# Interleaving the expert-table U and V passes of the dense PEER stage, with recycled activation slots

A Trainium2 kernel in Tile, reviewed for correctness before it was run.

## The reference

~~~python
import math
import jax, jax.numpy as jnp
from jax import lax
import numpy as np
D_MODEL = 1024
BATCH = 1
SEQ = 512
DEPTH = 1
RMS_EPS = 1e-6
NEG_INF = -1e30
S5_WIDTH = D_MODEL // 2
S5_GROUP = 16
S5_GROUPS = S5_WIDTH // S5_GROUP
S5_STATE = 64
N_Q_HEADS = 16
N_KV_HEADS = 4
HEAD_DIM = 64
Q_PER_KV = N_Q_HEADS // N_KV_HEADS
WINDOW = 128
ATTN_BLOCK = 128
N_BUCKETS = 32
MAX_DISTANCE = 128
PEER_HEADS = 8
PEER_KEY_DIM = 128
N_SUB_KEYS = 128
N_EXPERTS = N_SUB_KEYS * N_SUB_KEYS
PEER_TOPK = 16
PEER_TOKEN_BLOCK = 128
Q_WIDTH = N_Q_HEADS * HEAD_DIM
KV_WIDTH = N_KV_HEADS * HEAD_DIM
GATE_WIDTH = 2 * D_MODEL
IN_WIDTH = S5_WIDTH + Q_WIDTH + 2 * KV_WIDTH + GATE_WIDTH
kernel_name = "hybrid_s5_swa_peer_block"
def rms_norm(x, g):
    xf = x.astype(jnp.float32)
    r = lax.rsqrt(jnp.mean(xf * xf, axis=-1, keepdims=True) + RMS_EPS)
    return (xf * r).astype(x.dtype) * g
def _complex_scan_combine(c1, c2):
    a1r, a1i, b1r, b1i = c1
    a2r, a2i, b2r, b2i = c2
    ar = a2r * a1r - a2i * a1i
    ai = a2r * a1i + a2i * a1r
    br = a2r * b1r - a2i * b1i + b2r
    bi = a2r * b1i + a2i * b1r + b2i
    return (ar, ai, br, bi)
def s5_mixer(u, lam_re, lam_im, log_step, b_re, b_im, c_re, c_im, d_skip, w_glu):
    bsz, seq, _ = u.shape
    f32 = jnp.float32
    uf = u.astype(f32).reshape(bsz, seq, S5_GROUPS, S5_GROUP)
    lr, li = lam_re.astype(f32), lam_im.astype(f32)
    step = jnp.exp(log_step.astype(f32))[:, None]
    mag = jnp.exp(lr * step)
    abar_re = mag * jnp.cos(li * step)
    abar_im = mag * jnp.sin(li * step)
    den = lr * lr + li * li
    nr, ni = abar_re - 1.0, abar_im
    coef_re = ((nr * lr + ni * li) / den)[..., None]
    coef_im = ((ni * lr - nr * li) / den)[..., None]
    br, bi = b_re.astype(f32), b_im.astype(f32)
    bbar_re = coef_re * br - coef_im * bi
    bbar_im = coef_re * bi + coef_im * br
    bu_re = jnp.einsum('blgc,gpc->blgp', uf, bbar_re)
    bu_im = jnp.einsum('blgc,gpc->blgp', uf, bbar_im)
    a_re = jnp.broadcast_to(abar_re, bu_re.shape)
    a_im = jnp.broadcast_to(abar_im, bu_im.shape)
    _, _, h_re, h_im = lax.associative_scan(
        _complex_scan_combine, (a_re, a_im, bu_re, bu_im), axis=1)
    y = (jnp.einsum('blgp,gcp->blgc', h_re, c_re.astype(f32))
         - jnp.einsum('blgp,gcp->blgc', h_im, c_im.astype(f32))
         + d_skip.astype(f32) * uf)
    y = jax.nn.gelu(y.reshape(bsz, seq, S5_WIDTH), approximate=False).astype(u.dtype)
    ab = y @ w_glu
    a, b = jnp.split(ab, 2, axis=-1)
    return a * jax.nn.sigmoid(b)
def t5_bucket(dist):
    max_exact = N_BUCKETS // 2
    d_f = jnp.maximum(dist, 1).astype(jnp.float32)
    large = max_exact + (jnp.log(d_f / max_exact) / math.log(MAX_DISTANCE / max_exact)
                         * (N_BUCKETS - max_exact)).astype(jnp.int32)
    large = jnp.minimum(large, N_BUCKETS - 1)
    return jnp.where(dist < max_exact, dist, large)
def sliding_window_attention(q, k, v, q_norm_g, k_norm_g, rel_bias_table, sinks):
    bsz, seq, _ = q.shape
    nb = seq // ATTN_BLOCK
    q = rms_norm(q.reshape(bsz, seq, N_KV_HEADS, Q_PER_KV, HEAD_DIM), q_norm_g)
    k = rms_norm(k.reshape(bsz, seq, N_KV_HEADS, HEAD_DIM), k_norm_g)
    v = v.reshape(bsz, seq, N_KV_HEADS, HEAD_DIM)
    qb = q.reshape(bsz, nb, ATTN_BLOCK, N_KV_HEADS, Q_PER_KV, HEAD_DIM)
    def band(t):
        pad = jnp.pad(t, ((0, 0), (ATTN_BLOCK, 0), (0, 0), (0, 0)))
        prev = pad[:, :seq].reshape(bsz, nb, ATTN_BLOCK, N_KV_HEADS, HEAD_DIM)
        cur = t.reshape(bsz, nb, ATTN_BLOCK, N_KV_HEADS, HEAD_DIM)
        return jnp.concatenate([prev, cur], axis=2)
    kb, vb = band(k), band(v)
    scale = HEAD_DIM ** -0.5
    scores = jnp.einsum('bnqkgd,bnskd->bnkgqs', qb, kb).astype(jnp.float32) * scale
    qi = jnp.arange(ATTN_BLOCK)[:, None]
    si = jnp.arange(2 * ATTN_BLOCK)[None, :]
    dist = ATTN_BLOCK + qi - si
    band_ok = (dist >= 0) & (dist < WINDOW)
    bias = rel_bias_table.astype(jnp.float32)[t5_bucket(jnp.maximum(dist, 0))]
    bias = bias.transpose(2, 0, 1).reshape(N_KV_HEADS, Q_PER_KV, ATTN_BLOCK, 2 * ATTN_BLOCK)
    blk = jnp.arange(nb)[:, None, None]
    key_ok = (blk - 1) * ATTN_BLOCK + si[None] >= 0
    valid = (band_ok[None] & key_ok)[None, :, None, None]
    scores = jnp.where(valid, scores + bias, NEG_INF)
    sink = sinks.astype(jnp.float32).reshape(1, 1, N_KV_HEADS, Q_PER_KV, 1, 1)
    m = jnp.maximum(jnp.max(scores, axis=-1, keepdims=True), sink)
    p = jnp.exp(scores - m)
    p = p / (jnp.sum(p, axis=-1, keepdims=True) + jnp.exp(sink - m))
    out = jnp.einsum('bnkgqs,bnskd->bnqkgd', p.astype(vb.dtype), vb)
    return out.reshape(bsz, seq, Q_WIDTH)
def peer_mixer(xn, w_query, sub_keys, u_tab, v_tab):
    bsz, seq, d = xn.shape
    t = bsz * seq
    xt = xn.reshape(t, d)
    q = (xt @ w_query).reshape(t, PEER_HEADS, 2, PEER_KEY_DIM // 2)
    s = jnp.einsum('thkd,hknd->thkn', q, sub_keys).astype(jnp.float32)
    vals, idx = lax.top_k(s, PEER_TOPK)
    cand = (vals[:, :, 0, :, None] + vals[:, :, 1, None, :]).reshape(t, PEER_HEADS, PEER_TOPK * PEER_TOPK)
    best, pos = lax.top_k(cand, PEER_TOPK)
    i1 = jnp.take_along_axis(idx[:, :, 0], pos // PEER_TOPK, axis=-1)
    i2 = jnp.take_along_axis(idx[:, :, 1], pos % PEER_TOPK, axis=-1)
    expert = (i1 * N_SUB_KEYS + i2).reshape(t, PEER_HEADS * PEER_TOPK)
    gate = jax.nn.softmax(best, axis=-1).reshape(t, PEER_HEADS * PEER_TOPK)
    def block_fn(args):
        xb, eb, gb = args
        a = jnp.einsum('cd,ced->ce', xb, u_tab[eb]).astype(jnp.float32)
        w = (gb * jax.nn.gelu(a, approximate=False)).astype(xb.dtype)
        return jnp.einsum('ce,ced->cd', w, v_tab[eb])
    nblk = t // PEER_TOKEN_BLOCK
    out = lax.map(block_fn, (xt.reshape(nblk, PEER_TOKEN_BLOCK, d),
                             expert.reshape(nblk, PEER_TOKEN_BLOCK, -1),
                             gate.reshape(nblk, PEER_TOKEN_BLOCK, -1)))
    return out.reshape(bsz, seq, d)
def setup_inputs(seed: int = 0) -> dict:
    key = jax.random.key(seed)
    ks = jax.random.split(key, 26)
    f32 = jnp.float32
    L, D, G, P, C = DEPTH, D_MODEL, S5_GROUPS, S5_STATE, S5_GROUP
    nrm = lambda k, shape, s: jax.random.normal(k, shape, f32) * s
    inp = {}
    inp['x'] = nrm(ks[0], (BATCH, SEQ, D), 1.0)
    inp['ln1_g'] = 1.0 + nrm(ks[1], (L, D), 0.02)
    inp['w_in'] = nrm(ks[2], (L, D, IN_WIDTH), D ** -0.5)
    inp['b_gate'] = nrm(ks[3], (L, GATE_WIDTH), 0.02)
    inp['s5_lambda_re'] = -0.5 + nrm(ks[4], (L, G, P), 0.01)
    inp['s5_lambda_im'] = jnp.pi * jnp.arange(P, dtype=f32) + nrm(ks[5], (L, G, P), 0.01)
    inp['s5_log_step'] = jax.random.uniform(ks[6], (L, G), f32, math.log(1e-3), math.log(1e-1))
    inp['s5_b_re'] = nrm(ks[7], (L, G, P, C), (2 * C) ** -0.5)
    inp['s5_b_im'] = nrm(ks[8], (L, G, P, C), (2 * C) ** -0.5)
    inp['s5_c_re'] = nrm(ks[9], (L, G, C, P), P ** -0.5)
    inp['s5_c_im'] = nrm(ks[10], (L, G, C, P), P ** -0.5)
    inp['s5_d'] = nrm(ks[11], (L, G, C), 1.0)
    inp['s5_w_glu'] = nrm(ks[12], (L, S5_WIDTH, 2 * S5_WIDTH), S5_WIDTH ** -0.5)
    inp['w_s5_branch'] = nrm(ks[13], (L, S5_WIDTH, D), S5_WIDTH ** -0.5)
    inp['q_norm_g'] = 1.0 + nrm(ks[14], (L, HEAD_DIM), 0.02)
    inp['k_norm_g'] = 1.0 + nrm(ks[15], (L, HEAD_DIM), 0.02)
    inp['rel_bias_table'] = nrm(ks[16], (N_BUCKETS, N_Q_HEADS), 0.1)
    inp['attn_sinks'] = nrm(ks[17], (L, N_Q_HEADS), 0.5)
    inp['w_attn_branch'] = nrm(ks[18], (L, Q_WIDTH, D), Q_WIDTH ** -0.5)
    inp['w_out'] = nrm(ks[19], (L, D, D), D ** -0.5)
    inp['ln2_g'] = 1.0 + nrm(ks[20], (L, D), 0.02)
    inp['peer_w_query'] = nrm(ks[21], (L, D, PEER_HEADS * PEER_KEY_DIM), D ** -0.5)
    inp['peer_sub_keys'] = nrm(ks[22], (L, PEER_HEADS, 2, N_SUB_KEYS, PEER_KEY_DIM // 2), (PEER_KEY_DIM // 2) ** -0.5)
    inp['peer_u'] = nrm(ks[23], (L, N_EXPERTS, D), D ** -0.5)
    inp['peer_v'] = nrm(ks[24], (L, N_EXPERTS, D), D ** -0.5)
    return inp
def reference(x, ln1_g, w_in, b_gate, s5_lambda_re, s5_lambda_im, s5_log_step,
              s5_b_re, s5_b_im, s5_c_re, s5_c_im, s5_d, s5_w_glu, w_s5_branch,
              q_norm_g, k_norm_g, rel_bias_table, attn_sinks, w_attn_branch, w_out,
              ln2_g, peer_w_query, peer_sub_keys, peer_u, peer_v):
    splits = [S5_WIDTH, S5_WIDTH + Q_WIDTH, S5_WIDTH + Q_WIDTH + KV_WIDTH,
              S5_WIDTH + Q_WIDTH + 2 * KV_WIDTH]
    h = x
    for layer in range(DEPTH):
        xn = rms_norm(h, ln1_g[layer])
        proj = xn @ w_in[layer]
        u_s5, q, k, v, gate_logits = jnp.split(proj, splits, axis=-1)
        gates = jax.nn.sigmoid(gate_logits + b_gate[layer])
        g_s5, g_attn = jnp.split(gates, 2, axis=-1)
        y_s5 = s5_mixer(u_s5, s5_lambda_re[layer], s5_lambda_im[layer], s5_log_step[layer],
                        s5_b_re[layer], s5_b_im[layer], s5_c_re[layer], s5_c_im[layer],
                        s5_d[layer], s5_w_glu[layer]) @ w_s5_branch[layer]
        y_attn = sliding_window_attention(q, k, v, q_norm_g[layer], k_norm_g[layer],
                                          rel_bias_table, attn_sinks[layer]) @ w_attn_branch[layer]
        h = h + (g_s5 * y_s5 + g_attn * y_attn) @ w_out[layer]
        xn2 = rms_norm(h, ln2_g[layer])
        h = h + peer_mixer(xn2, peer_w_query[layer], peer_sub_keys[layer],
                           peer_u[layer], peer_v[layer])
    return h
_drawn_inputs = setup_inputs
def setup_inputs(seed=0):
    import zlib
    import numpy as np
    out = dict(_drawn_inputs(seed))
    spreads = {}
    factors = {'ln1_g': 8.0,
     'b_gate': 8.0,
     's5_lambda_re': 8.0,
     's5_lambda_im': 3.413,
     's5_log_step': 3.449,
     's5_b_re': 4.704,
     's5_b_im': 4.792,
     's5_c_re': 4.737,
     's5_c_im': 4.688,
     'q_norm_g': 8.0,
     'k_norm_g': 8.0,
     'rel_bias_table': 6.806,
     'attn_sinks': 8.0,
     'ln2_g': 8.0,
     'peer_w_query': 3.824,
     'peer_sub_keys': 3.831,
     'peer_u': 4.241,
     'peer_v': 3.823}
    for name, (base, spread) in spreads.items():
        noise = np.random.default_rng([zlib.crc32(name.encode()), seed]).standard_normal(out[name].shape)
        drawn = base * np.exp(spread * noise) if base else spread * noise
        out[name] = __import__('jax').numpy.asarray(drawn.astype(out[name].dtype))
    for name, factor in factors.items():
        out[name] = (out[name] * factor).astype(out[name].dtype)
    return out
~~~

## The kernel before

This version passed the check below.

Parts that the change does not touch are left out, as marked.

~~~python
import math
from contextlib import ExitStack
import numpy as np
import concourse.bass as bass
import concourse.tile as tile
from concourse import mybir
from concourse.masks import make_identity
F32 = mybir.dt.float32
F32R = mybir.dt.float32r
F16 = mybir.dt.float16
I32 = mybir.dt.int32
U32 = mybir.dt.uint32
AF = mybir.ActivationFunctionType
ALU = mybir.AluOpType
AX = mybir.AxisListType
T = 512
D = 1024
NT = T // 128
KD = D // 128
EPS = 1e-6
NEG = -1e30
def r32(ap):
    return ap.bitcast(F32)
def run_some(gen, credit, add):
    credit += add
    while credit > 0:
        c = next(gen, None)
        if c is None:
            return 0.0
        credit -= c
    return credit
def weave(main, total, other, cost):
    credit = 0.0
    for c in main:
        yield c
        credit += c * cost / total
        while credit > 0:
            c2 = next(other, None)
            if c2 is None:
                credit = -1e9
                break
# ... lines 42 to 44 left out
class Builder:
    RATE_A, RATE_S, RATE_V, RATE_G = 2.0, 1.2, 1.28, 6.0
    G0, S5C, G1, RATE_Q = 0, 70.0, 8.0, 3.0
    DEEP = 3
    AHEAD = 3
    NT0, NT1, KEY = 2, 2, 3
    ROWS = 2
    LAG = 1
    RATE_H, RATE_T, END = 5.5, 6.0, 2
    POOL_U, POOL_R = 2, (0,)
    RES, WB, SOLO = (15, 7), (3, 3), 2.0
# ... lines 56 to 60 left out
    def nm(self, s):
        self.n += 1
        return f"{s}_{self.n}"
    def split(self, hi, lo, src, half=False):
        if half:
            self.nc.scalar.activation(hi, src, AF.Copy, scale=0.5)
            self.nc.vector.scalar_tensor_tensor(lo, src, 0.5, r32(hi), op0=ALU.mult, op1=ALU.subtract)
        else:
            self.nc.scalar.copy(hi, src)
            self.nc.vector.tensor_sub(lo, src, r32(hi))
# ... lines 71 to 75 left out
    def rsqrt(self, pool, ms, n, newton=1):
        nc = self.nc
        s = pool.tile([128, n], F32, tag="rs_s", name=self.nm("rs_s"))
        y = pool.tile([128, n], F32, tag="rs_y", name=self.nm("rs_y"))
        t = pool.tile([128, n], F32, tag="rs_t", name=self.nm("rs_t"))
        nc.scalar.sqrt(s, ms)
        nc.vector.reciprocal(y, s)
        for _ in range(newton):
# ... lines 84 to 86 left out
            nc.vector.tensor_mul(y, y, t)
        return y
    def unit(self, *loads):
        nc = self.nc
        raw = self.wb.tile([128, D], F32, tag="raw", name=self.nm("raw"), bufs=self.WB[0])
        for view, src in loads:
            nc.sync.dma_start(out=view(raw), in_=src)
        self.units += 1
        return self.unit_split(raw, self.units >= 0 and self.units % self.POOL_U in self.POOL_R)
    def unit_split(self, raw, pool_lo=False):
        hi = self.wb.tile([128, D], F32R, tag="hi", name=self.nm("hi"), bufs=self.WB[1])
        lo = self.wb.tile([128, D], F32R, tag="lo", name=self.nm("lo"), bufs=self.WB[1])
        self.nc.scalar.copy(hi, raw)
        (self.nc.gpsimd if pool_lo else self.nc.vector).tensor_sub(lo, raw, r32(hi))
        return hi, lo
    def unit_cols(self, w, c0, cols):
        n = D // cols
        src = w[:, c0:c0 + cols].rearrange("(k p) c -> p k c", p=128)
        view = lambda t: t.rearrange("p (k c) -> p k c", c=cols)
        assert src.shape[1] == n
        return [view(t) for t in self.unit((view, src))]
    def norm(self, pool, xts):
        nc = self.nc
        n = len(xts)
        ss = pool.tile([128, n], F32, tag="n_ss", name=self.nm("n_ss"))
        for i, xt in enumerate(xts):
            sq = pool.tile([128, D], F32, tag=f"n_sq{i % 2}", name=self.nm("n_sq"), bufs=1)
            if i % 2:
                nc.vector.scalar_tensor_tensor(sq, xt, 1.0, xt, op0=ALU.mult, op1=ALU.mult, accum_out=ss[:, i:i + 1])
            else:
                nc.scalar.activation(sq, xt, AF.Square, accum_out=ss[:, i:i + 1])
        nc.vector.tensor_scalar(ss, ss, 1.0 / D, EPS, op0=ALU.mult, op1=ALU.add)
        r = self.rsqrt(pool, ss, n)
        for i, xt in enumerate(xts):
            if i % 2:
                nc.scalar.activation(xt, xt, AF.Copy, scale=r[:, i:i + 1])
            else:
                nc.vector.tensor_scalar(xt, xt, r[:, i:i + 1], None, op0=ALU.mult)
    def norm_T(self, xts, gT, hi, lo, j0):
        nc = self.nc
        n = len(xts)
        cols = slice(j0 * 128, (j0 + n) * 128)
        for k in range(KD):
            ps = self.ptr.tile([128, n * 128], F32, tag="tr", name=self.nm("ntr"))
# ... lines 131 to 135 left out
    def rms_rows(self, pool, xts, r):
        nc = self.nc
        n = len(xts)
        ss = pool.tile([128, n], F32, name="x_ss")
        for j, xt in enumerate(xts):
            sq = pool.tile([128, D], F32, tag="x_sq", name=self.nm("x_sq"), bufs=2)
            if j % 2:
                nc.vector.scalar_tensor_tensor(sq, xt, 1.0, xt, op0=ALU.mult, op1=ALU.mult, accum_out=ss[:, j:j + 1])
            else:
                nc.scalar.activation(sq, xt, AF.Square, accum_out=ss[:, j:j + 1])
        nc.vector.tensor_scalar(ss, ss, 1.0 / D, EPS, op0=ALU.mult, op1=ALU.add)
        nc.vector.tensor_copy(r, self.rsqrt(pool, ss, n))
    def x_part(self, i, g1, xh, xl):
        nc = self.nc
        raw = self.wb.tile([128, 2, T], F32, tag="raw", name=self.nm("xraw"), bufs=self.WB[0])
        src = self.i["xT"][:, 2 * i:2 * i + 2, :]
        if i == 0:
            for c in range(2):
                nc.sync.dma_start(out=raw[:, c], in_=src[:, c])
        else:
            nc.sync.dma_start(out=raw, in_=src)
        def split(c):
            k = 2 * i + c
            g = g1[:, k:k + 1]
            nc.scalar.activation(xh[:, k, :], raw[:, c, :], AF.Copy, scale=g)
            nc.vector.scalar_tensor_tensor(xl[:, k, :], raw[:, c, :], g, r32(xh[:, k, :]), op0=ALU.mult, op1=ALU.subtract)
        return split
    def poly(self, p, r, coefs):
        nc = self.nc
# ... lines 165 to 167 left out
    def round_(self, out, x, scale):
# ... lines 169 to 172 left out
        nc.vector.tensor_scalar(out, out, -magic, None, op0=ALU.add)
    def reduce_(self, r, x, k, parts, tmp):
        nc = self.nc
        src = x
        for c in parts:
            nc.vector.scalar_tensor_tensor(r, k, -c, src, op0=ALU.mult, op1=ALU.add)
            src = r
    def exp_(self, pool, x, tag):
        nc = self.nc
        mk = lambda s, dt=F32: pool.tile([128, 16], dt, tag=f"x_{s}", name=self.nm(f"x_{s}"))
        out = pool.tile([128, 16], F32, tag=tag, name=self.nm(tag))
# ... lines 184 to 192 left out
        nc.vector.tensor_mul(out, p, ki.bitcast(F32))
        return out
    def sincos_(self, pool, x):
        nc = self.nc
        mk = lambda s: pool.tile([128, 16], F32, tag=f"sc_{s}", name=self.nm(f"sc_{s}"))
# ... lines 198 to 225 left out
        nc.vector.tensor_sub(cs, cs, t)
        return sn, cs
    def cmul(self, pool, outr, outi, ar, ai, br, bi, shape, tag, eng=None):
        eng = eng or self.nc.vector
        sl = tuple(slice(None) for _ in shape)
        t1 = pool.tile(shape, F32, tag=f"cm1{tag}", name=self.nm("cm1"))
        t2 = pool.tile(shape, F32, tag=f"cm2{tag}", name=self.nm("cm2"))
        t3 = pool.tile(shape, F32, tag=f"cm3{tag}", name=self.nm("cm3"))
        t4 = pool.tile(shape, F32, tag=f"cm4{tag}", name=self.nm("cm4"))
# ... lines 235 to 237 left out
        eng.tensor_mul(t4, ai, br)
        for o in (outr if isinstance(outr, list) else [(outr, sl)]):
            eng.tensor_sub(o[0], t1[o[1]], t2[o[1]])
        for o in (outi if isinstance(outi, list) else [(outi, sl)]):
            eng.tensor_add(o[0], t3[o[1]], t4[o[1]])
    def s5_params(self, P, tp, res):
        nc, I = self.nc, self.i
        t16 = lambda s: P.tile([128, 16], F32, name=self.nm(s))
# ... lines 246 to 249 left out
        b_re, b_im, c_re, c_im = (P.tile([128, 16, 16], F32, name=self.nm("bc")) for _ in range(4))
# ... lines 251 to 255 left out
        a1 = tp.tile([128, 16], F32, name="ang1")
# ... lines 257 to 314 left out
        co, si = (P.tile([128, 16, 128], F32, name=n) for n in ("co", "si"))
# ... lines 316 to 318 left out
        for zr, zi in turns:
            b = lambda a: a[:, :, None].to_broadcast([128, 16, m])
            step = 16 if m < 16 else 256 // m
            for g in range(0, 16, step):
                G = slice(g, g + step)
# ... lines 324 to 326 left out
        f_re = P.tile([128, 16, 5, 2, 16], F32, name="f_re")
        f_im = P.tile([128, 16, 5, 2, 16], F32, name="f_im")
        el = [P.tile([128, 16, 128], F32, name=f"el{i}") for i in range(2)]
        tt = P.tile([128, 16, 128], F32, name="tt")
        i4 = tp.tile([128, 32], F32, name="i4")
# ... lines 332 to 337 left out
        w_re = tp.tile([128, 8, 4, 2, 16], F32, name="w_re")
        w_im = tp.tile([128, 8, 4, 2, 16], F32, name="w_im")
        bb_re, bb_im = tp.tile(sh, F32, name="bb_re"), tp.tile(sh, F32, name="bb_im")
        for t in (w_re, w_im):
            nc.gpsimd.memset(t, 0.0)
        for gh in range(2):
            G = slice(8 * gh, 8 * gh + 8)
# ... lines 345 to 356 left out
            for g0 in range(0, 8, 4):
                GG = slice(8 * gh + g0, 8 * gh + g0 + 4)
                for src, dst in ((w_re, el[0]), (w_im, el[1])):
                    ps = self.ptr.tile([128, 4, 128], F32, tag="tr", name=self.nm("wtr"))
# ... lines 361 to 363 left out
                ps = self.ptr.tile([128, 4, 128], F32, tag="tr", name=self.nm("kps"))
                wr = [tp.tile([128, 4, 4, 32], F32, tag=f"wrep{i}", name=self.nm("wrep")) for i in range(2)]
# ... lines 366 to 372 left out
                di = tp.tile([128, 4, 32], F32, tag="di", name=self.nm("di"))
# ... lines 374 to 381 left out
    def s5_mix(self, pool, S, up, yg):
        nc = self.nc
        for k in range(4):
            g0 = 4 * k
            G = slice(g0, g0 + 4)
            mk = lambda n: pool.tile([128, 4, 128], F32, tag=f"m_{n}", name=self.nm(f"m_{n}"))
            pe = []
            for i in range(2):
                ps = self.pmm.tile([128, 4, 128], F32, tag="mm", name=self.nm("eps"))
# ... lines 391 to 416 left out
            py = self.pmm.tile([128, 4, 128], F32, tag="mm", name=self.nm("yps"))
# ... lines 418 to 426 left out
    def proj_u(self, xh, xl, up):
        nc = self.nc
        for kk in range(4):
            wh, wl = self.unit_cols(self.i["w_in"], kk * 128, 128)
            ps = self.psc.tile([128, T], F32, tag="sc", name=self.nm("ups"))
            for k in range(KD):
                self.mm3(ps, wh[:, k, :], wl[:, k, :], xh[:, k, :], xl[:, k, :], k == 0, k == KD - 1)
            ut = self.ep.tile([128, T], F32, tag="e2", name=self.nm("ut"), bufs=1)
# ... lines 435 to 441 left out
    def proj_tok(self, xh, xl, c0, evac, x_part=None):
        ps = [self.pmm.tile([128, 512], F32, tag="mm", name=self.nm("tps")) for _ in range(NT)]
# ... lines 444 to 458 left out
    def proj_kv(self, xh, xl, kv, pool, before):
        nc = self.nc
        ss = pool.tile([128, NT * 4], F32, name="k_ss")
        def ev(j, ps):
            r = self.rx[:, j:j + 1]
            nc.scalar.activation(kv[:, :, j, :], ps.rearrange("p (w c) -> p w c", w=2), AF.Copy, scale=r)
            sq = self.ep.tile([128, 512], F32, tag="e2", name=self.nm("sq"), bufs=1)
# ... lines 466 to 473 left out
    def proj_q(self, xh, xl, ssq, qd, pool):
        nc = self.nc
        ep = self.ep
        for g in range(2):
            def ev_q(j, ps, g=g):
                qt = ep.tile([128, 512], F32, tag="e1", name=self.nm("qt"))
                sq = ep.tile([128, 512], F32, tag="e2", name=self.nm("sq"), bufs=1)
# ... lines 481 to 487 left out
        rms = pool.tile([128, NT * 16], F32, name="rms")
        nc.vector.tensor_scalar(rms, ssq.rearrange("p a b -> p (a b)"), 1.0 / 64, EPS, op0=ALU.mult, op1=ALU.add)
        self.rq = self.rsqrt(pool, rms, NT * 16).rearrange("p (a b) -> p a b", b=16)
    def proj_gates(self, xh, xl, bg, gd):
        nc = self.nc
        for m in range(16):
            wh, wl = self.unit_cols(self.i["w_in"], 2048 + m * 128, 128)
            ps = self.gpsum[0].tile([128, T], F32, tag=self.gpsum[1], name=self.nm("gps"))
            for k in range(KD):
                self.mm3(ps, wh[:, k, :], wl[:, k, :], xh[:, k, :], xl[:, k, :], k == 0, k == KD - 1)
            g = self.ep.tile([128, T], F32, tag="e1", name=self.nm("gt"))
# ... lines 499 to 502 left out
    def kv_prep(self, kv, kH, kL, vH, vL, gk):
        nc = self.nc
        for pr in range(2):
            ps = self.ptr.tile([128, T], F32, tag="tr", name=self.nm("ktr"))
# ... lines 507 to 517 left out
    def attn_q(self, pool, n, qd, gq):
        nc = self.nc
        q = pool.tile([128, D], F32, tag="a_q", name=self.nm("a_q"), bufs=1)
        nc.sync.dma_start(out=q, in_=qd[n])
        qs = pool.tile([128, 16, 128], F32R, tag="a_qs", name=self.nm("a_qs"))
        for g in range(2):
            ps = self.ptr.tile([128, 4, 128], F32, tag="tr", name=self.nm("qtr"))
# ... lines 525 to 535 left out
    def attn_scores(self, pool, n, kvh, qs, rq, bias, sink, kH, kL):
        nc = self.nc
        T_ = lambda sh, tag: pool.tile(sh, F32, tag=tag, name=self.nm(tag), bufs=4)
        w = 128 if n == 0 else 256
        k0 = 0 if n == 0 else (n - 1) * 128
        H = slice(4 * kvh, 4 * kvh + 4)
        sc = T_([128, 4, 256], "a_sc")[:, :, :w]
        for i in range(4):
            h = 4 * kvh + i
            if i % 2 == 0:
                ps = self.psc.tile([128, 2, 256], F32, tag="sc", name=self.nm("scp"))
# ... lines 547 to 562 left out
    def attn_pv(self, pool, n, kvh, sc, vH, vL, aH, aL, psum):
# ... lines 564 to 566 left out
        po = psum[0].tile([128, 4, 128], F32, tag=psum[1], name=self.nm("pvo"))
        half, v = divmod(kvh, 2)
        for kk in range(nk):
            ps = self.ptr.tile([128, 4, 128], F32, tag="tr", name=self.nm("ptr"))
            for i in range(4):
                nc.tensor.transpose(ps[:, i, :], sc[:, i, kk * 128:kk * 128 + 128], self.ident)
            ph = pool.tile([128, 4, 128], F32R, tag="a_ph", name=self.nm("a_ph"))
            pl = pool.tile([128, 4, 128], F32R, tag="a_pl", name=self.nm("a_pl"))
# ... lines 575 to 581 left out
    def bias_table(self, pool, dp):
        nc, I = self.nc, self.i
        tab = pool.tile([32, 16], F32, name="rb_t")
        oh = pool.tile([32, 384], F32, name="rb_o")
        mk = pool.tile([16, 384], F32, name="rb_m")
# ... lines 587 to 589 left out
        ps = self.ptr.tile([16, 384], F32, tag="tr", name="rb_p")
        nc.tensor.matmul(ps, tab, oh, start=True, stop=True)
        nc.vector.tensor_add(mk, mk, ps)
        bd = dp.tile([16, 128, 384], F32, name="bias_d")
        nc.scalar.dma_start(out=bd, in_=mk[:, None, :].to_broadcast([16, 128, 384]))
        return bass.AP(tensor=bd.tensor, offset=bd.offset + 127, ap=[[383, 128], [128 * 384, 16], [1, 256]])
    def glu(self, pool, yg, zH, zL):
        nc = self.nc
        yh = pool.tile([128, 4, T], F32R, name="yg_h")
        yl = pool.tile([128, 4, T], F32R, name="yg_l")
# ... lines 600 to 602 left out
        for c in range(4):
# ... lines 604 to 608 left out
            for part in (1, 0):
                p = self.pmm.tile([128, T], F32, tag="mm", name=self.nm("glp"))
# ... lines 611 to 613 left out
            sg = self.ep.tile([128, T], F32, tag="e1", name=self.nm("sg"))
            nc.scalar.activation(sg, ps[0], AF.Tanh, scale=0.5)
            z = self.ep.tile([128, T], F32, tag="e2", name=self.nm("z"), bufs=1)
# ... lines 617 to 621 left out
    def s5_branch(self, zH, zL, gd, sd):
        nc = self.nc
        for blk in range(4):
            wh, wl = self.unit_cols(self.i["w_s5b"], blk * 256, 256)
            for cc in range(2):
                m = 2 * blk + cc
                c = slice(cc * 128, cc * 128 + 128)
                ps = self.pmm.tile([128, T], F32, tag="mm", name=self.nm("sbp"))
                for k in range(4):
                    self.mm3(ps, wh[:, k, c], wl[:, k, c], zH[:, k, :], zL[:, k, :], k == 0, k == 3)
                g = self.ep.tile([128, T], F32, tag="e3", name=self.nm("gl"), bufs=1)
                nc.scalar.dma_start(out=g, in_=gd[m])
                o = self.ep.tile([128, T], F32, tag="e1", name=self.nm("sbo"))
# ... lines 635 to 637 left out
    def attn_branch(self, pool, half, aH, aL, gd, sd, mH, mL, psum):
# ... lines 639 to 642 left out
        for m in range(8):
# ... lines 644 to 646 left out
            mk = lambda n: pool.tile([128, 256], F32, tag=n, name=self.nm(n))
# ... lines 648 to 650 left out
            ps = psum[0].tile([128, T], F32, tag=psum[1], name=self.nm("abp"))[:, 0:256]
# ... lines 652 to 657 left out
    def x_rows(self, pool, j0):
        h = [pool.tile([128, D], F32, tag=f"h{j}", name=self.nm("h")) for j in range(2)]
# ... lines 660 to 662 left out
    def out_proj(self, mH, mL, h):
        nc = self.nc
        po = [[self.pmm.tile([128, 512], F32, tag="mm", name=self.nm("ops")) for _ in range(2)] for _ in range(2)]
# ... lines 666 to 673 left out
    def pool(self, es, name, **kw):
        return es.enter_context(self.tc.tile_pool(name=name, bufs=kw.pop("bufs", 1), **kw))
    def front(self, hd, ah, ys):
        tc, nc, I, L = self.tc, self.nc, self.i, self.pool
        R = "right"
        dp = self.dp
        qd = dp.tile([NT, 128, D], F32, name="q_d")
        gd = dp.tile([16, 128, T], F32, name="g_d")
        sd = dp.tile([8, 128, T], F32, name="s_d")
# ... lines 683 to 686 left out
        ssq = kp.tile([128, NT, 16], F32, name="ssq")
        small = {}
        for n, c in (("g1", KD), ("b_gate", 16), ("gq", 1), ("gk", 1)):
            small[n] = kp.tile([128, c], F32, name=n + "_s")
            (nc.sync if n == "g1" else nc.scalar).dma_start(out=small[n], in_=I[n])
        sink = kp.tile([128, 16], F32, name="sink")
# ... lines 693 to 696 left out
        yg = L(ys, "yp", side=R).tile([128, 4, 4, 128], F32, name="yg")
        xs = ys.enter_context(ExitStack())
        xp = L(xs, "xp", side=R)
        xh = xp.tile([128, KD, T], F32R, name="xh")
        xl = xp.tile([128, KD, T], F32R, name="xl")
        self.rb = xp.tile([128, T], F32, name="rb")
        vs = xs.enter_context(ExitStack())
        kv = L(vs, "kvp", side=R).tile([128, 2, NT, 256], F32, name="kv")
        with ExitStack() as ss:
            sp = L(ss, "s5p")
            up = sp.tile([128, 16, 128], F32, name="up")
            self.rx = kp.tile([128, NT], F32, name="rx")
            rb = self.rb
            def rows():
                with tc.tile_pool(name="np", bufs=1, side=R) as np_:
                    xts = [np_.tile([128, D], F32, name=f"n_x{j}") for j in range(NT)]
# ... lines 713 to 715 left out
                    ps = self.ptr.tile([128, T], F32, tag="tr", name="rb_ps")
                    for j in range(NT):
                        rr = np_.tile([128, 128], F32, tag="rr", name=self.nm("rr"), bufs=2)
# ... lines 719 to 732 left out
            with tc.tile_pool(name="tp", bufs=1, side=R) as tp:
                bias_src = self.bias_table(tp, dp)
                S = {}
                for _ in weave(proj(), 82.0 + 5.2 * self.G0, self.s5_params(sp, tp, S), self.S5C):
                    pass
            with tc.tile_pool(name="smp", bufs=1, side=R) as smp:
# ... lines 739 to 742 left out
        bias = a2.tile([128, 16, 256], F32, name="bias")
        nc.scalar.dma_start(out=bias, in_=bias_src)
        kH = a2.tile([128, 4, T], F32R, name="kH")
        kL = a2.tile([128, 4, T], F32R, name="kL")
        vH = a2.tile([128, NT, 256], F32R, name="vH")
        vL = a2.tile([128, NT, 256], F32R, name="vL")
# ... lines 749 to 753 left out
        def scores(n, kvh):
            if n not in qs:
                qs[n] = self.attn_q(a3, n, qd, gq)
            wait.append((n, kvh, self.attn_scores(a3, n, kvh, qs[n], self.rq, bias, sink, kH, kL)))
        units = [(n, kvh) for n in range(NT) for kvh in range(4)]
        for u in units[:self.DEEP]:
# ... lines 760 to 764 left out
        aH = ap.tile([128, 8, T], F32R, name="aH")
        aL = ap.tile([128, 8, T], F32R, name="aL")
        zs = ExitStack()
        zp = L(zs, "zp", side=R)
        zH = zp.tile([128, 4, T], F32R, name="zH")
        zL = zp.tile([128, 4, T], F32R, name="zL")
# ... lines 771 to 774 left out
        def fill2():
            zs.close()
            mp = L(ms0, "mp0", side=R)
            m0.extend(mp.tile([128, 8, 256], F32R, name=n) for n in ("m0H", "m0L"))
            h0.extend(self.x_rows(mp, 0))
            with tc.tile_pool(name="bp0", bufs=2, side=R) as bp:
# ... lines 781 to 795 left out
        for u in units[self.DEEP:]:
            scores(*u)
            more(pvs)
            self.attn_pv(a3, *wait.pop(0), vH, vL, aH, aL, (self.pmm, "mm"))
            pvs += 1
            more(pvs)
# ... lines 802 to 805 left out
        self.units = -1000
        while wait:
            self.attn_pv(a3, *wait.pop(0), vH, vL, aH, aL, (self.psc, "sc"))
            state[1] = run_some(second, state[1], self.RATE_T)
        for _ in second:
# ... lines 811 to 814 left out
    def sub_keys(self, pool, tmp):
        nc = self.nc
        kh = pool.tile([128, 8, 256], F32R, name="keys_h")
        kl = pool.tile([128, 8, 256], F32R, name="keys_l")
        for g in range(2):
            G = slice(4 * g, 4 * g + 4)
            raw = tmp.tile([128, D], F32, tag="n_sq0", name=self.nm("keys"), bufs=1)
# ... lines 822 to 828 left out
    def query(self, pool, half, xh, xl, keys, S):
# ... lines 830 to 832 left out
        def scores(h, qh, ql):
            ps = self.pmm.tile([128, 2, 256], F32, tag="mm", name=self.nm("sps"))
# ... lines 835 to 840 left out
        for h in range(8):
            wh, wl = self.unit_cols(self.i["w_query"], h * 128, 128)
            ps = self.psc.tile([128, T], F32, tag="sc", name=self.nm("qps"))[:, 0:256]
# ... lines 844 to 847 left out
            qh = pool.tile([128, 256], F32R, tag="qh", name=self.nm("qh"), bufs=2)
            ql = pool.tile([128, 256], F32R, tag="ql", name=self.nm("ql"), bufs=2)
# ... lines 850 to 853 left out
    def top16(self, pool, lists, n):
        nc = self.nc
        s2 = [pool.tile([128, n], F32, tag=f"t_s2_{n}", name=self.nm("t_s2"), bufs=4) for _ in lists]
# ... lines 857 to 866 left out
    def rank_tables(self, pool):
        nc = self.nc
        self.rank = pool.tile([128, 16, 128], F16, name="rank")
        nc.gpsimd.iota(self.rank, pattern=[[1, 16], [0, 128]], base=0, channel_multiplier=0, allow_small_or_imprecise_dtypes=True)
        self.begin = pool.tile([128, 8, 128], F16, name="begin")
        self.length = pool.tile([128, 8, 128], F16, name="length")
# ... lines 873 to 878 left out
    def topk(self, pool, S, i12, gate):
        nc = self.nc
        mk = lambda sh, n, dt=F32, **kw: pool.tile(sh, dt, tag=f"t_{n}", name=self.nm(f"t_{n}"), **kw)
# ... lines 882 to 947 left out
    def gate_matrix(self, pool, i12, gate, Gd, tile_no, cost=1.25):
        nc = self.nc
        mk = lambda sh, n, dt=F32, **kw: pool.tile(sh, dt, tag=f"g_{n}", name=self.nm(f"g_{n}"), **kw)
        fl = lambda a: a.rearrange("p a b -> p (a b)")
        ps = self.ptr.tile([128, 4, 128], F32, tag="tr", name=self.nm("gtr"))
# ... lines 953 to 956 left out
        nc.scalar.copy(iT, ps[:, 0:2, :])
        gs = mk([128, 128], "gs")
        gf = mk([128, 128], "gf")
        gh = mk([128, 128], "gh", F16)
        gl = mk([128, 128], "gl", F16)
        nc.vector.tensor_scalar(gs, ps[:, 2, :], 4096.0, None, op0=ALU.mult)
        nc.vector.tensor_copy(gh, gs)
        nc.vector.tensor_copy(gf, gh)
        nc.vector.tensor_sub(gl, gs, gf)
        yield 1.0
        TS, TB = self.TS, 8
        for t0 in range(0, 128, TS):
            st = mk([128, 128, TS], "st", bufs=2)
            for t1 in range(t0, t0 + TS, TB):
# ... lines 971 to 980 left out
                for ta in range(0, TB, 4):
                    pg = self.pmm.tile([128, 4, 128], F32, tag="mm", name=self.nm("pg"))
# ... lines 983 to 989 left out
    def table_load(self, u):
        raw = self.wb.tile([128, D], F32, tag="raw", name=self.nm("t_raw"), bufs=self.WB[0])
        if u < 128:
            self.nc.sync.dma_start(out=raw.rearrange("p (k e) -> p k e", e=128), in_=self.i["peer_uT"][u])
        else:
            self.nc.sync.dma_start(out=raw, in_=self.i["peer_v"][(u - 128) * 128:(u - 127) * 128, :])
        return raw
    def a_mm(self, hl, xh, xl, dst):
        nc = self.nc
        nt = xh.shape[-1]
        hi, lo = (t.rearrange("p (k e) -> p k e", e=128) for t in hl)
        ps = self.psc.tile([128, T], F32, tag="sc", name=self.nm("pa"))[:, 0:nt]
        for k in range(KD):
            self.mm3(ps, hi[:, k, :], lo[:, k, :], xh[:, k, :], xl[:, k, :], k == 0, k == KD - 1)
        nc.scalar.activation(dst, ps, AF.Gelu)
    def g_load(self, pool, b, Gd):
        g = pool.tile([128, Gd.shape[0], self.GB, self.TS], F32, tag="v_g", name=self.nm("v_g"), bufs=2)
        self.nc.sync.dma_start(out=g, in_=Gd[:, :, b:b + self.GB, :].rearrange("g p b t -> p g b t"))
        return g
    def w_prep(self, pool, a, g):
        nc = self.nc
        w = pool.tile(list(a.shape), F32, tag="v_w", name=self.nm("v_w"), bufs=2)
        wh = pool.tile(list(a.shape), F32R, tag="v_wh", name=self.nm("v_wh"), bufs=3)
        wl = pool.tile(list(a.shape), F32R, tag="v_wl", name=self.nm("v_wl"), bufs=3)
        sp = lambda t: t.rearrange("p (g t) -> p g t", t=self.TS)
        nc.vector.tensor_mul(sp(w), sp(a), g)
        self.split(wh, wl, w)
        return wh, wl
    def v_mm(self, hl, w, po, first, last):
        mm = self.nc.tensor.matmul
        (hi, lo), (wh, wl) = hl, w
        for j in range(len(po)):
            c = slice(j * 128, j * 128 + 128)
            hs = [slice(0, 512), slice(512, 1024)]
            for i in range(2):
                mm(po[j][i], wh[:, c], hi[:, hs[i]], start=first, stop=False)
                mm(po[j][i], wh[:, c], lo[:, hs[i]], start=False, stop=False)
            for i in range(2):
                mm(po[j][i], wl[:, c], hi[:, hs[i]], start=False, stop=last)
    def sparse_tile(self, pool, rows_pool, xrow, ef, gate, hd, out):
        nc = self.nc
        fl = lambda a: a.rearrange("p a b -> p (a b)")
        ei = pool.tile([128, 128], I32, name="sp_ei")
        nc.vector.tensor_copy(ei, fl(ef))
        av = pool.tile([128, 128], F32, name="sp_a")
        acc = pool.tile([128, D], F32, name="sp_acc")
        nc.scalar.dma_start(out=acc, in_=hd)
        GS, AHEAD = 32, self.AHEAD
        us, vs = ([(n, s) for s in range(128)] for n in ("peer_u", "peer_v"))
        rows, us = us[:GS], us[GS:]
        while vs:
            group, vs = vs[:GS], vs[GS:]
            rows, us = rows + us[:self.LAG], us[self.LAG:]
            rows.append(("gelu", group[0][1]))
            for v in group:
                rows.append(v)
                if us and us[0][1] < group[-1][1] + 1 + GS:
                    rows.append(us.pop(0))
        kinds, rows = rows, [r for r in rows if r[0] != "gelu"]
        got = {}
        def gather(k):
            if k < len(rows):
                n, s = rows[k]
                got[k] = rows_pool.tile([128, D], F32, tag="sp_row", name=self.nm("sp_row"), bufs=AHEAD + 1)
# ... lines 1054 to 1059 left out
        for n, s in kinds:
# ... lines 1061 to 1065 left out
            gather(k + AHEAD)
            r = got.pop(k)
            k += 1
            if n == "peer_u":
                nc.vector.scalar_tensor_tensor(r, r, 1.0, xrow, op0=ALU.mult, op1=ALU.mult, accum_out=av[:, s:s + 1])
            else:
                nc.vector.scalar_tensor_tensor(acc, r, av[:, s:s + 1], acc, op0=ALU.mult, op1=ALU.add)
            yield 1.2
        nc.sync.dma_start(out=out, in_=acc)
    def run(self, out):
        tc, nc, I, L = self.tc, self.nc, self.i, self.pool
        PS = bass.MemoryType.PSUM
        ET = mybir.EngineType
        NB, DT = 128, T - 128
        with ExitStack() as fs:
            dp = L(fs, "dp2", space=bass.MemoryType.DRAM)
            hd = dp.tile([NT, 128, D], F32, name="h_d")
            self.TS, self.GB = 16, 8
            Gd = dp.tile([DT // self.TS, 128, NB, self.TS], F32, name="G_d")
            Ad = dp.tile([NB, 128, DT], F32, name="A_d")
            self.dp = dp
            self.wb = L(fs, "wb")
            self.psc = L(fs, "psc", bufs=2, space=PS)
            gs = fs.enter_context(ExitStack())
            self.ptr = L(gs, "ptr", bufs=2, space=PS)
            self.pmm = L(gs, "pmm", bufs=4, space=PS)
            with ExitStack() as ys:
                aH, aL, gd, sd, m0, h0, ms0 = self.front(hd, ys, ys)
                sq = L(fs, "spq")
                xrow = sq.tile([128, D], F32, name="xrow")
                ef0 = sq.tile([128, 8, 16], F32, name="ef0")
                gate0 = sq.tile([128, 8, 16], F32, name="gate0")
                xp = L(fs, "xp2")
                xh, xl = (xp.tile([128, KD, T], F32R, name=n) for n in ("x2h", "x2l"))
                ms = fs.enter_context(ExitStack())
                mp = L(ms, "mp")
                m1 = [mp.tile([128, 8, 256], F32R, name=n) for n in ("m1H", "m1L")]
                np_ = L(ms, "np2", bufs=1)
                g2 = np_.tile([128, KD], F32, name="g2")
# ... lines 1105 to 1114 left out
                with tc.tile_pool(name="bp", bufs=2, side="right") as bp:
                    for m, _ in enumerate(self.attn_branch(bp, 1, aH, aL, gd, sd, *m1, (self.psc, "sc"))):
                        if m == self.NT0:
                            self.norm_T(h0, g2, xh, xl, 0)
                        if m == self.KEY:
                            keys = self.sub_keys(qp, np_)
            Sa = L(fs, "Sa", side="right")
            Sb = L(fs, "Sb", side="right")
            rs = fs.enter_context(ExitStack())
            tp = L(rs, "tkp", side="right")
            self.rank_tables(tp)
            mkS = lambda pool, j: pool.tile([128, 8, 2, 128], F32, tag="S", name=f"S{j}", bufs=2)
            S = [mkS((Sa, Sa, Sb, Sb)[j], j) for j in range(NT)]
            for _ in self.out_proj(*m1, h1):
                pass
            rest_half(h1, 1)
            for m, _ in enumerate(self.query(qp, 0, xh, xl, keys, S)):
                if m == self.NT1:
                    self.norm_T(h1, g2, xh, xl, 2)
            N1, N2 = self.RES
            free = []
            gp = []
            self.ready = self.done = False
            fl = lambda a: a.rearrange("p a b -> p (a b)")
            def early():
                before = None
                for j in range(NT):
                    i12 = tp.tile([128, 2, 128], F32, tag="i12", name=self.nm("i12"), bufs=2)
                    if j == 0:
                        gate = gate0
                    else:
                        gate = tp.tile([128, 8, 16], F32, tag="gate", name=self.nm("gate"), bufs=2)
                    work = self.topk(tp, S[j], i12, gate)
                    yield from weave(work, 31.0, before, 23.0) if before else work
                    if j == 0:
                        nc.vector.scalar_tensor_tensor(fl(ef0), i12[:, 0], 128.0, i12[:, 1], op0=ALU.mult, op1=ALU.add)
                    self.ready = True
                    more = (Sa, Sa, Sb, Sb)[j].tile([128, 2048], F32, tag="S", name=f"A_mid{j}", bufs=2)
                    free.extend(more[:, n * DT:n * DT + DT] for n in range(2048 // DT))
                    if j:
                        before = self.gate_matrix(gp[0], i12, gate, Gd, j - 1, 1.25 if j < NT - 1 else self.SOLO)
                yield from before
                self.done = True
            bg, t_bg, t_sp = early(), 0.0, 0.0
            for _ in self.query(qp, 1, xh, xl, keys, S[2:]):
                t_bg = run_some(bg, t_bg, self.RATE_Q)
            ms.close()
            rows = L(fs, "rows")
            A1 = L(fs, "ares1").tile([128, N1, DT], F32, name="A_first")
            free[:0] = [A1[:, n, :] for n in range(N1)]
            sparse = self.sparse_tile(sq, rows, xrow, ef0, gate0, hd[0], out[0])
            self.units = -1000
            gp.append(L(rs, "gmp", side="right"))
            raws, parts, ws, gg, as_ = {}, {}, {}, {}, {}
            A2 = po = vp = None
            with tc.manual_schedule(engines={ET.DVE, ET.Pool}):
                for u in range(-4, 2 * NB):
                    if u + 4 < 2 * NB:
                        raws[u + 4] = self.table_load(u + 4)
                    if u + 2 >= 0 and u + 2 < 2 * NB:
                        parts[u + 2] = self.unit_split(raws.pop(u + 2))
                    if vp:
                        b = u + 8 - NB
                        if 0 <= b < NB and b % self.GB == 0:
                            gg[b] = self.g_load(vp, b, Gd)
                        b = u + 4 - NB
                        if 0 <= b < NB and b not in as_:
                            as_[b] = vp.tile([128, DT], F32, tag="v_a", name=self.nm("v_a"), bufs=4)
                            nc.sync.dma_start(out=as_[b], in_=Ad[b])
                        b = u + 2 - NB
                        if 0 <= b < NB:
                            ws[b] = self.w_prep(vp, as_.pop(b), gg[b - b % self.GB][:, :, b % self.GB, :])
                    if u < 0:
                        continue
                    if u < NB:
                        kept = bool(free)
                        dst = free.pop(0) if kept else self.wb.tile([128, DT], F32, tag="u_g", name=self.nm("u_g"), bufs=2)
                        self.a_mm(parts.pop(u), xh[:, :, 128:], xl[:, :, 128:], dst)
                        if kept:
                            as_[u] = dst
                        else:
                            nc.scalar.dma_start(out=Ad[u], in_=dst)
                        t_bg = run_some(bg, t_bg, self.RATE_A)
                        if u >= 4 and self.ready:
                            t_sp = run_some(sparse, t_sp, self.RATE_S)
                        if u == NB - 10:
                            for _ in bg:
                                pass
                        if A2 is None and self.done:
                            rs.close()
                            gs.close()
                            pv = L(fs, "pv", space=PS)
                            po = [[pv.tile([128, 512], F32, name=f"po{j}{i}") for i in range(2)] for j in range(DT // 128)]
                            A2 = L(fs, "ares2", side="right").tile([128, N2, DT], F32, name="A_last")
                            free.extend(A2[:, n, :] for n in range(N2))
                            vp = L(fs, "vp", side="right")
                    else:
                        b = u - NB
                        if b == NB - self.END:
                            for _ in sparse:
                                pass
                        if b == NB - 1:
                            fo = [self.wb.tile([128, D], F32, tag="raw", name=self.nm("fo"), bufs=self.WB[0])
                                  for j in range(DT // 128)]
                            for j, o in enumerate(fo):
                                nc.scalar.dma_start(out=o, in_=hd[j + 1])
                        self.v_mm(parts.pop(u), ws.pop(b), po, b == 0, b == NB - 1)
                        t_sp = run_some(sparse, t_sp, self.RATE_V)
                for j in range(DT // 128):
                    for i in range(2):
                        c = slice(512 * i, 512 * i + 512)
                        nc.vector.tensor_add(fo[j][:, c], fo[j][:, c], po[j][i])
                        (nc.scalar if i else nc.sync).dma_start(out=out[j + 1][:, c], in_=fo[j][:, c])
    def consts(self, pool):
        nc = self.nc
        self.ident = pool.tile([128, 128], F32, name="ident")
        make_identity(nc, self.ident)
        first = pool.tile([128, 1], F32, name="first")
        nc.vector.memset(first, 0.0)
        nc.scalar.activation(first, first, AF.Square)
        self.iota16 = pool.tile([128, 128, 8], F16, name="iota16")
        nc.gpsimd.iota(self.iota16, pattern=[[1, 128], [0, 8]], base=0, channel_multiplier=0, allow_small_or_imprecise_dtypes=True)
def block_kernel(tc, ins, out):
    b = Builder(tc, ins, None)
    with tc.tile_pool(name="cp", bufs=1) as cp:
        b.consts(cp)
        b.run(out)
def lay(inp):
# ... lines 1243 to 1260 left out
    o["s5_d"] = f(np.tile(i["s5_d"][0].reshape(16, 32).T, (4, 1)))
# ... lines 1262 to 1265 left out
    o["gq"] = f(np.tile(i["q_norm_g"][0], 2)[:, None])
    o["gk"] = f(np.tile(i["k_norm_g"][0], 2)[:, None])
# ... lines 1268 to 1280 left out
    o["peer_uT"] = f(i["peer_u"][0].reshape(128, 128, KD, 128).transpose(0, 3, 2, 1))
    return o
def kernel(**inputs):
    import concourse.bacc as _bacc
# ... lines 1285 to 1289 left out
    for name, a in arrays.items():
        ins[name] = nc.dram_tensor(name, a.shape, mybir.dt.from_np(a.dtype), kind="ExternalInput").ap()
    out = nc.dram_tensor("out_0_dram", (NT, 128, D), F32, kind="ExternalOutput").ap()
    with _tile.TileContext(nc, schedule_with_timeline_sim=True) as tc:
        block_kernel(tc, ins, out)
    r = _run(nc, [arrays], core_ids=[0])
    return r.results[0]["out_0_dram"].reshape(1, T, D)
~~~

## The change

The dense PEER stage used to run all 128 U blocks before the first V block. Now only the first 80 U blocks run alone, and the other 48 are spread among the 128 V blocks by a precomputed `order` list, with loads, splits and weight preparation issued a fixed number of list positions ahead. An activation slot returns to `free` once its V block has consumed it, so the extra `A_last` buffer goes away and fewer activations travel through DRAM. The work rates for the background top-k and the sparse tile are retuned to the new mix.

~~~diff
--- before.py
+++ after.py
@@ -42,18 +42,19 @@
             credit -= c2
             yield c2
     yield from other
 class Builder:
-    RATE_A, RATE_S, RATE_V, RATE_G = 2.0, 1.2, 1.28, 6.0
+    RATE_A, RATE_S, RATE_V, RATE_G = 2.6, 0.84, 1.4, 6.0
+    ALONE = 80
     G0, S5C, G1, RATE_Q = 0, 70.0, 8.0, 3.0
     DEEP = 3
     AHEAD = 3
     NT0, NT1, KEY = 2, 2, 3
     ROWS = 2
     LAG = 1
     RATE_H, RATE_T, END = 5.5, 6.0, 2
     POOL_U, POOL_R = 2, (0,)
-    RES, WB, SOLO = (15, 7), (3, 3), 2.0
+    RES, WB, SOLO = 15, (3, 3), 2.0
     def __init__(self, tc, ins, outs, dbg=None):
         self.tc, self.nc, self.i, self.o = tc, tc.nc, ins, outs
         self.dbg = dbg or {}
         self.n = 0
@@ -1130,9 +1131,9 @@
             rest_half(h1, 1)
             for m, _ in enumerate(self.query(qp, 0, xh, xl, keys, S)):
                 if m == self.NT1:
                     self.norm_T(h1, g2, xh, xl, 2)
-            N1, N2 = self.RES
+            N1 = self.RES
             free = []
             gp = []
             self.ready = self.done = False
             fl = lambda a: a.rearrange("p a b -> p (a b)")
@@ -1165,62 +1166,72 @@
             sparse = self.sparse_tile(sq, rows, xrow, ef0, gate0, hd[0], out[0])
             self.units = -1000
             gp.append(L(rs, "gmp", side="right"))
             raws, parts, ws, gg, as_ = {}, {}, {}, {}, {}
-            A2 = po = vp = None
+            po = vp = None
+            order, n = [(0, u) for u in range(self.ALONE)], self.ALONE
+            for b in range(NB):
+                while n < NB and (n - self.ALONE) * NB <= b * (NB - self.ALONE):
+                    order.append((0, n))
+                    n += 1
+                order.append((1, b))
+            homes = {}
+            def ahead(i, n):
+                return order[i + n] if 0 <= i + n < len(order) else (2, 0)
             with tc.manual_schedule(engines={ET.DVE, ET.Pool}):
-                for u in range(-4, 2 * NB):
-                    if u + 4 < 2 * NB:
-                        raws[u + 4] = self.table_load(u + 4)
-                    if u + 2 >= 0 and u + 2 < 2 * NB:
-                        parts[u + 2] = self.unit_split(raws.pop(u + 2))
+                for i in range(-4, len(order)):
+                    v, b = ahead(i, 4)
+                    if v < 2:
+                        raws[v, b] = self.table_load(v * NB + b)
+                    if ahead(i, 2)[0] < 2:
+                        parts[ahead(i, 2)] = self.unit_split(raws.pop(ahead(i, 2)))
                     if vp:
-                        b = u + 8 - NB
-                        if 0 <= b < NB and b % self.GB == 0:
+                        v, b = ahead(i, 8)
+                        if v == 1 and b % self.GB == 0:
                             gg[b] = self.g_load(vp, b, Gd)
-                        b = u + 4 - NB
-                        if 0 <= b < NB and b not in as_:
+                        v, b = ahead(i, 4)
+                        if v == 1 and b not in as_:
                             as_[b] = vp.tile([128, DT], F32, tag="v_a", name=self.nm("v_a"), bufs=4)
                             nc.sync.dma_start(out=as_[b], in_=Ad[b])
-                        b = u + 2 - NB
-                        if 0 <= b < NB:
+                        v, b = ahead(i, 2)
+                        if v == 1:
                             ws[b] = self.w_prep(vp, as_.pop(b), gg[b - b % self.GB][:, :, b % self.GB, :])
-                    if u < 0:
+                            if b in homes:
+                                free.append(homes.pop(b))
+                    if i < 0:
                         continue
-                    if u < NB:
+                    v, b = order[i]
+                    if v == 0:
                         kept = bool(free)
                         dst = free.pop(0) if kept else self.wb.tile([128, DT], F32, tag="u_g", name=self.nm("u_g"), bufs=2)
-                        self.a_mm(parts.pop(u), xh[:, :, 128:], xl[:, :, 128:], dst)
+                        self.a_mm(parts.pop((0, b)), xh[:, :, 128:], xl[:, :, 128:], dst)
                         if kept:
-                            as_[u] = dst
+                            as_[b] = homes[b] = dst
                         else:
-                            nc.scalar.dma_start(out=Ad[u], in_=dst)
-                        t_bg = run_some(bg, t_bg, self.RATE_A)
-                        if u >= 4 and self.ready:
-                            t_sp = run_some(sparse, t_sp, self.RATE_S)
-                        if u == NB - 10:
-                            for _ in bg:
-                                pass
-                        if A2 is None and self.done:
-                            rs.close()
-                            gs.close()
-                            pv = L(fs, "pv", space=PS)
-                            po = [[pv.tile([128, 512], F32, name=f"po{j}{i}") for i in range(2)] for j in range(DT // 128)]
-                            A2 = L(fs, "ares2", side="right").tile([128, N2, DT], F32, name="A_last")
-                            free.extend(A2[:, n, :] for n in range(N2))
-                            vp = L(fs, "vp", side="right")
+                            nc.scalar.dma_start(out=Ad[b], in_=dst)
                     else:
-                        b = u - NB
                         if b == NB - self.END:
                             for _ in sparse:
                                 pass
                         if b == NB - 1:
                             fo = [self.wb.tile([128, D], F32, tag="raw", name=self.nm("fo"), bufs=self.WB[0])
                                   for j in range(DT // 128)]
                             for j, o in enumerate(fo):
                                 nc.scalar.dma_start(out=o, in_=hd[j + 1])
-                        self.v_mm(parts.pop(u), ws.pop(b), po, b == 0, b == NB - 1)
-                        t_sp = run_some(sparse, t_sp, self.RATE_V)
+                        self.v_mm(parts.pop((1, b)), ws.pop(b), po, b == 0, b == NB - 1)
+                    if not vp:
+                        t_bg = run_some(bg, t_bg, self.RATE_A)
+                        if i == self.ALONE - 10:
+                            for _ in bg:
+                                pass
+                    if i >= 4 and self.ready:
+                        t_sp = run_some(sparse, t_sp, self.RATE_V if vp else self.RATE_S)
+                    if not vp and self.done:
+                        rs.close()
+                        gs.close()
+                        pv = L(fs, "pv", space=PS)
+                        po = [[pv.tile([128, 512], F32, name=f"po{j}{i}") for i in range(2)] for j in range(DT // 128)]
+                        vp = L(fs, "vp", side="right")
                 for j in range(DT // 128):
                     for i in range(2):
                         c = slice(512 * i, 512 * i + 512)
                         nc.vector.tensor_add(fo[j][:, c], fo[j][:, c], po[j][i])
~~~

## The check

The check is the build for the chip, then a run in the instruction-level simulator with its race detector on. The run must end, and the outputs must be finite and agree with the reference within bounds. The ways it can end:

A. it passes
B. a data race: two accesses to the same memory (SBUF, PSUM or DRAM) that nothing orders, a PSUM bank conflict among them
C. a semaphore race: a wait that different increments can meet, or an increment or clear that is not ordered with a wait and can change what the wait sees
D. deadlock or hang: instructions wait on each other for ever, whether the build finds the cycle, the simulator stops, or the run times out
E. NaN or inf turns up in an output or on the way
F. wrong values: finite, but they differ from the reference by more than the check allows
G. a read of memory that was never written or still holds another tile's data, or an access out of bounds
H. the build refuses the kernel: no space, an operand or instruction that the hardware rules do not allow, or a check of the builder such as low-precision accumulation
I. the chip stops the program with an error

## The review, before the run

The riskiest part is the order between producing an activation block (U b) and consuming it (V b). This was trivial when all U blocks preceded all V blocks.

**Order list.** U n (n ≥ 80) is appended before V b once `(n - self.ALONE) * NB <= b * (NB - self.ALONE)`, that is b ≥ (n−80)·8/3. V b sits at index 80 + (number of late U blocks so far) + b.
- n=125 gives b=120, n=126 gives b=123, and n=127 gives 125.33, so b=126.
- The tail is 249:(0,126), 250:(1,123), 251:(1,124), 252:(1,125), 253:(0,127), 254:(1,126), 255:(1,127).

**Prefetch against production.** The activation is fetched at `ahead(i, 4)` and consumed by `w_prep` at `ahead(i, 2)`. Both come before the trip's own `a_mm`. U b must therefore sit at least five positions before V b.
- V 125: fetched at 248, U 125 done at 245. Safe.
- V 126: fetched at 250, U 126 done at 249. Safe by one trip.
- V 127: fetched at 251, but U 127 runs only at 253. At trip 251, `b not in as_` is true for 127, so `nc.sync.dma_start(out=as_[b], in_=Ad[b])` reads `Ad[127]` before any instruction has written it.
- At trip 253, `as_.pop(b)` hands that tile to `w_prep`, which stands above the `a_mm` of U 127.

Dependency tracking cannot repair this. In program order the read comes first, so a later store would only be ordered behind it. Slots have been returning to `free` by then, so U 127 is most likely kept on chip and `Ad[127]` is never written at all. The result goes into `as_[127]`, which nobody reads.

The DRAM tile `A_d` as a whole already has writers, so its allocation does not stop the build. The simulator holds NaN in the unwritten block. If no check stopped it on the way, NaN would enter `v_a`, pass `tensor_mul` and `split` into wh and wl, and the final V matmuls would put it into all six `po` banks. Every token row from 128 to 511 would be affected.

**Other areas checked**
- Start of V: (1,0) is at index 81. `bg` is drained at the latest at i=70, so `vp` exists from trip 71. The first `g_load` is at trip 73 and the first activation fetch slot at 77. Safe.
- `v_g`, bufs=2: successive groups are at least 10 positions apart. A third group is loaded after the first group's last `w_prep`. Safe.
- `v_a`, bufs=4, and `v_wh`/`v_wl`, bufs=3: lookaheads of 4 and 2 never need more. `raw` and `hi`/`lo` keep their old distances.
- Recycled homes: `free.append(homes.pop(b))` follows the `w_prep` that reads the slot. The next ACT write is a tracked write-after-read. Safe.
- PSUM: `psc` 2 + `po` 6 = 8 banks, after `gs.close()` frees `ptr` and `pmm`. U groups use `psc`, so their starts do not clear the open `po` groups. The Trainium skill's "PSUM — Partial Sum Buffer" page limits that clearing to the bank written.
- SBUF: dropping `A_last` saves 7·384·4 = 10752 bytes per partition, and nothing new is allocated.
- Sparse tile: 256 steps of 1.2 are driven at the new rates and drained at `b == NB - self.END`. An exhausted generator is harmless.
- `fo` takes three `raw` slots at the last trip, when `raws` is empty. Safe.
- DVE and Pool program order: every producer they need is earlier, apart from the stale block, which waits on nothing. No cycle was found.

The place that deserves the least trust is the `Ad` prefetch for the last V block. The remaining doubt is the form of the report: a non-finite value found on the way, or a refused read of unwritten memory. If DRAM held zeros instead, block 127's experts would be missing and the values would be wrong.

Chances: A 3%, B 2%, C 1%, D 3%, E 46%, F 6%, G 36%, H 2%, I 1%.

Forecast: E.

## The result

The version produced NaN or inf.

~~~text
NonfiniteError: A_d_72 has 49152 nan elements, 100%
~~~

## The repair

A later version passed the same check. Against the failing version:

~~~diff
--- before.py
+++ after.py
@@ -1164,19 +1164,19 @@
             A1 = L(fs, "ares1").tile([128, N1, DT], F32, name="A_first")
             free[:0] = [A1[:, n, :] for n in range(N1)]
             sparse = self.sparse_tile(sq, rows, xrow, ef0, gate0, hd[0], out[0])
             self.units = -1000
             gp.append(L(rs, "gmp", side="right"))
             raws, parts, ws, gg, as_ = {}, {}, {}, {}, {}
             po = vp = None
             order, n = [(0, u) for u in range(self.ALONE)], self.ALONE
             for b in range(NB):
-                while n < NB and (n - self.ALONE) * NB <= b * (NB - self.ALONE):
+                while n < NB and (n - self.ALONE) * (NB - 28) <= b * (NB - self.ALONE):
                     order.append((0, n))
                     n += 1
                 order.append((1, b))
             homes = {}
             def ahead(i, n):
                 return order[i + n] if 0 <= i + n < len(order) else (2, 0)
             with tc.manual_schedule(engines={ET.DVE, ET.Pool}):
                 for i in range(-4, len(order)):
                     v, b = ahead(i, 4)
~~~

## Why

**The fault.** The `order` list places U 127 too late for the prefetch of V 127. The placement comes from `while n < NB and (n - self.ALONE) * NB <= b * (NB - self.ALONE):`.

With ALONE = 80 and NB = 128, U n goes in just before V ceil((n−80)·8/3).
- U b (b ≥ 80) stands at index b + ceil((b−80)·8/3).
- V b stands at index b + 80 + min(48, floor(3b/8)+1).

The consumer does not start at V b's own index. `v, b = ahead(i, 4)` tests `b not in as_` and issues the load four trips earlier, and it stands above that trip's `a_mm`. So U b must be at least five positions ahead of V b. The distances at the end of the list are:

| b | U index | V index | distance |
|---|---|---|---|
| 125 | 245 | 252 | 7 |
| 126 | 249 | 254 | 5 |
| 127 | 253 | 255 | 2 |

Block 126 just fits and block 127 does not.

**Events.** At trip 251, `ahead(i, 4)` is (1, 127). `as_` has no entry 127, because U 127 has not been emitted. The code takes the DRAM path, `nc.sync.dma_start(out=as_[b], in_=Ad[b])`. Nothing has written `Ad[127]`, so the simulator's NaN fill is what gets read.

One block of `Ad` is 128 × 384 = 49152 elements. That is the number in "A_d_72 has 49152 nan elements, 100%": one whole block, all of it unwritten.

`Ad[127]` is in fact never written. By trip 253 every V block up to 126 has passed `w_prep`, and each kept slot has gone back through `free.append(homes.pop(b))`. `free` is therefore not empty, `kept` is true, and U 127's result stays in SBUF. It is stored with `as_[b] = homes[b] = dst`, after `as_.pop(b)` in the same trip has already handed the wrong tile to `w_prep`. Tile's tracking cannot help, since it orders accesses as the program lists them and the read has no writer before it.

**The repair.** Its one changed line replaces `* NB` on the left by `* (NB - 28)`. U n now goes before V ceil((n−80)·25/12).
- U 127 lands before V 98, at index 225.
- V 127 stays at index 255, so the distance is 30.
- For b ≥ 98 the distance is 128 − ceil((b−80)·25/12), which is smallest at b = 127. For smaller late b it is larger.

At trip 251 block 127 is therefore either in `as_` or already stored to `Ad[127]`, with the load ordered behind the store. This is a cure: the right value is produced before it is fetched, and the check is not loosened. Everything else in the rework, including the rates, slot recycling and pool openings, is unchanged between the failing and the passing version, so none of it had to change for the check to pass.

By the same arithmetic a slack of 3 in place of 28 would already give block 127 a distance of 5 (not run).

**Not settled.** The message gives neither the block number nor the instruction. Block 127 follows from the index arithmetic and from the element count matching exactly one block.

## On a chip

Yes, by the code: a chip would load whatever bytes `Ad[127]` happened to hold and use them as activations for expert block 127, while the real ones are discarded. Rows 128 to 511 would then be wrong wherever a token selects an expert of that block, or non-finite if the old bytes were. No run on a chip is shown.

## The review in hindsight

The review was right in cause and in letter. The deciding step was to turn the prefetch into a distance, "U b must therefore sit at least five positions before V b", and then to write out the tail of `order` with indices. The middle of the list looks comfortable; only the last entries show distances of 7, 5 and 2.

One point was left softer than the code allows. "U 127 is most likely kept on chip" can be counted: by trip 253 every earlier block has passed `w_prep` and each kept slot has been given back, so `free` cannot be empty and `Ad[127]` is never written.

The path through `tensor_mul`, `split` and the `po` banks was not needed. The tool's message names the DRAM tile itself, not anything downstream of it.

## What to carry to other kernels

When two passes that ran one after the other are interleaved, write out the index of each producer and of its consumer's earliest prefetch, and check the smallest distance over the whole list. Look at the last entries above all, where a proportional merge brings the two streams together. The distance must be at least the prefetch depth plus one when the prefetch stands above the producer in the loop body. A fallback such as `b not in as_` that means "it must be in DRAM" turns a late producer into a silent read of unwritten memory; an assert that the block was produced would expose it.
